# A change to a kernel

A Trainium2 kernel in Tile. Each change is traced through the code before it is run; then its result is given, and at the end why.

## The inputs

From the reference program:

~~~python
D_MODEL = 1024
BATCH = 1
SEQ = 512
DEPTH = 1
HEAD_DIM = 64
HEADS_PER_GROUP = 4
ATTN_PAIRS = ((128, 1), (512, 4), (2048, 16))
N_GROUPS = 3
N_ATTN_HEADS = N_GROUPS * HEADS_PER_GROUP
ATTN_WIDTH = N_ATTN_HEADS * HEAD_DIM
ATTN_OUT_WIDTH = HEADS_PER_GROUP * HEAD_DIM
ATTN_BLOCK = 128
ALIBI_MAX_EXP = 8.0
CONF_WIDTH = 768
CONF_KERNEL = 31
SC_WIDTH = 768
SC_KERNEL = 3
N_BRANCHES = 3
D_FF = 2816
FFN_KERNEL = 3
NORM_EPS = 1e-6
IN_WIDTHS = (ATTN_WIDTH, ATTN_WIDTH, ATTN_WIDTH, CONF_WIDTH, CONF_WIDTH, SC_WIDTH, SC_WIDTH, SC_WIDTH, N_BRANCHES * D_MODEL)
IN_WIDTH = 3 * ATTN_WIDTH + 2 * CONF_WIDTH + 3 * SC_WIDTH + N_BRANCHES * D_MODEL
kernel_name = 'hybrid_dilated_attn_conformer_shortconv_block'
_first_inputs = setup_inputs
_narrow_inputs = setup_inputs
~~~

The reference program's inputs, by name, type and shape:

~~~text
x: float32 [1, 512, 1024]
norm1_g: float32 [1, 1024]
w_in: float32 [1, 1024, 9216]
conf_dw_w: float32 [1, 31, 768]
conf_dw_b: float32 [1, 768]
conf_ln_g: float32 [1, 768]
conf_ln_b: float32 [1, 768]
w_conf_out: float32 [1, 768, 1024]
sc_dw_w: float32 [1, 3, 768]
w_sc_out: float32 [1, 768, 1024]
w_attn_out: float32 [1, 256, 1024]
w_o: float32 [1, 1024, 1024]
norm2_g: float32 [1, 1024]
w_up: float32 [1, 1024, 5632]
ffn_dw_w: float32 [1, 3, 5632]
w_down: float32 [1, 2816, 1024]
final_g: float32 [1024]
~~~

## The kernel

This version passes the check below.

~~~python
from collections import deque
from contextlib import ExitStack
import numpy as np
import concourse.bass as bass
import concourse.tile as tile
from concourse import mybir
from concourse._compat import with_exitstack
F32 = mybir.dt.float32
F32R = mybir.dt.float32r
AF = mybir.ActivationFunctionType
ALU = mybir.AluOpType
AX = mybir.AxisListType
P = 128
D = 1024
S = 512
KD = D // P
HEADS = 4
HD = 64
CONF = 768
KC = CONF // P
CONF_K = 31
DFF = 2816
KF = DFF // P
EPS = 1e-6
NEG = -1e30
N_HEADS_ALL = 12
UNIT = 8
N_UNITS = 1280
QUAD = ("r11", "s1", "s2", "r12", "s3", "s4", "r22")
MID = 1
WARM, WIDE = 16, 256
EVERY = 1
RAW = 3
KEEP = 3
CONV = 1.4
GAP = 2
BUSY, FREE = 2.4, 2.7
QFREE = 1.4
G1, G2 = 0, 8
CW = 16
CB = CW + KC * CONF_K
LG = CB + KC
LB = LG + KC
SW = LB + KC
FW = SW + KC * 3
NPAR = FW + 2 * KF * 3
BRANCHES = (("w_sc_out", 2, KC), ("w_attn_out", 0, 2), ("w_conf_out", 1, KC))
def quad_units(name, pairs):
    return [(name, 2 * i + odd, p[f]) for f, odd in ((0, 0), (0, 1), (1, 0), (1, 1)) for p in pairs for i in range(KD // 2)]
def plan():
    steps = [("n", c) for c in range(54)]
    c = 54
    for name, _, n in BRANCHES:
        for q in range(2):
            steps += [(kind, c) for kind in QUAD]
            c += 4
            if name == "w_sc_out":
                continue
            steps += [("n", c + i) for i in range(n // 2)]
            c += n // 2
    steps += [("n", i) for i in range(c, N_UNITS // UNIT)]
    return steps
def weight_units():
    aw = CONF // P
    a0, g0 = 18, 18 + aw
    b0, c0, x0 = 30, 36, 42
    gate0 = 48
    u = []
    for j in range(KC):
        for k in range(KD):
            u += [("w_in", k, a0 + j), ("w_in", k, g0 + j)]
    for g in range(3):
        for m in (0, 6):
            for p in range(2):
                u += [("w_in", k, m + 2 * g + p) for k in range(KD)]
        if g == 0:
            for k in range(KD):
                u += [("w_in", k, 12 + p) for p in range(2)]
    for k in range(KD):
        u += [("w_in", k, 14 + p) for p in range(4)]
    for j in range(KC):
        for m in (c0, x0, b0):
            u += [("w_in", k, m + j) for k in range(KD)]
    u += [("w_sc_out", k, j) for j in range(KD) for k in range(KC)]
    for name, br, n in BRANCHES:
        for q in range(2):
            c = gate0 + br * KD + 4 * q
            u += quad_units("w_in", [(c, c + 1), (c + 2, c + 3)])
            u += [(name, k, 4 * q + i) for i in range(4) for k in range(n)] if name != "w_sc_out" else []
    for j in range(KD):
        u += [("w_o", k, j) for k in range(KD)]
    for j in range(KF):
        for m in (j, KF + j):
            u += [("w_up", k, m) for k in range(KD)]
    for k in range(KF):
        u += [("w_down", k, c) for c in range(KD)]
    assert len(u) == N_UNITS
    return u
def score_bias():
    slopes = np.exp2(-8.0 * np.arange(1, N_HEADS_ALL + 1, dtype=np.float32) / np.float32(N_HEADS_ALL)).astype(np.float32)
    i = np.arange(P)
    out = np.zeros((4, P, 512), np.float32)
    q, k = i[:, None], np.arange(256)[None, :]
    steps = q + P - k
    ok = (steps >= 0) & (steps <= 128)
    for p in range(2):
        for h in range(2):
            b = np.where(ok, -(slopes[2 * p + h] * steps.astype(np.float32)), np.float32(NEG))
            out[p, :, h * 256 : (h + 1) * 256] = b
    s1 = i[:, None] - i[None, :]
    s2 = s1 // 4
    ok1 = (s1 >= 0) & (s1 <= 128)
    ok2 = (s1 >= 0) & (s2 <= 128) & (s1 % 4 == 0)
    for p in range(2):
        for h in range(2):
            b1 = np.where(ok1, -(slopes[4 + 2 * p + h] * (s1 * 4).astype(np.float32)), np.float32(NEG))
            b2 = np.where(ok2, -(slopes[8 + 2 * p + h] * (s2 * 16).astype(np.float32)), np.float32(NEG))
            out[2 + p, :, h * 256 : h * 256 + 128] = b1
            out[2 + p, :, h * 256 + 128 : (h + 1) * 256] = b2
    return out
def selector():
    s = np.zeros((4, 256), np.float32)
    for h in range(4):
        s[h, (h // 2) * 128 + (h % 2) * 64 : (h // 2) * 128 + (h % 2) * 64 + 64] = 1.0
    return s
@with_exitstack
def trunk(ctx: ExitStack, tc: tile.TileContext, xT, wts, par, bias, sel, ident, fg, out):
    nc = tc.nc
    cp = ctx.enter_context(tc.tile_pool(name="cp", bufs=1))
    wp = ctx.enter_context(tc.tile_pool(name="wp", bufs=3))
    tp = ctx.enter_context(tc.tile_pool(name="tp", bufs=49))
    ap = ctx.enter_context(tc.tile_pool(name="ap", bufs=KC))
    sp = ctx.enter_context(tc.tile_pool(name="sp", bufs=2))
    kp = ctx.enter_context(tc.tile_pool(name="kp", bufs=8))
    psum = ctx.enter_context(ExitStack())
    banks = {}
    def share(**kinds):
        psum.close()
        for n, bufs in kinds.items():
            banks[n] = psum.enter_context(tc.tile_pool(name=f"{n}{bufs}", bufs=bufs, space=bass.MemoryType.PSUM))
    share(ps=8)
    V, A, T = nc.vector, nc.scalar, nc.tensor
    def t512(dt=F32, name="t"):
        return tp.tile([P, S], dt, tag="t", name=name)
    def long_tile(name):
        return ap.tile([P, S + CONF_K - 1], F32, tag="ap", name=name)
    def ps512(name="ps"):
        return banks["ps"].tile([P, 512], F32, tag="ps", name=name)
    steps = plan()
    chunks = {}
    w32s = {}
    quarters = {}
    anchor = [None]
    def w_tile(c, name):
        return wp.tile([P, UNIT * P], F32, tag="w32", name=f"{name}_{c}", bufs=W32)
    def w_load(c, i, load=((0, UNIT * P),)):
        if c not in w32s:
            w32s[c] = w_tile(c, "w32")
        for a, b in load:
            nc.sync.dma_start(w32s[c][:, a:b], wts[i][:, a:b])
        return w32s[c]
    def w_source(c):
        kind, i = steps[c]
        if c in w32s:
            return
        if kind == "n":
            w_load(c, i)
            return
        def quarter(n):
            t = w_tile(c, n)
            nc.sync.dma_start(t, wts[i + ("r11", "r12", "r21", "r22").index(n)])
            quarters[i, n] = t
            return t
        q = lambda n: quarters[i, n]
        sub = lambda o, a, b: V.tensor_tensor(out=o, in0=a, in1=b, op=ALU.subtract)
        if kind in ("r11", "r12"):
            t = quarter(kind)
        elif kind == "s1":
            a, b = quarter("r21"), quarter("r22")
            t = quarters[i, "s"] = w_tile(c, "s")
            nc.gpsimd.tensor_tensor(out=t, in0=a, in1=b, op=ALU.add)
        elif kind == "s2":
            t = q("s")
            sub(t, t, q("r11"))
        elif kind == "s3":
            t = q("r11")
            nc.gpsimd.tensor_tensor(out=t, in0=t, in1=q("r21"), op=ALU.subtract)
        elif kind == "s4":
            t = q("r12")
            sub(t, t, q("s"))
        else:
            t = q("r22")
        w32s[c] = t
    def w_parts(c):
        if c not in chunks:
            chunks[c] = tuple(wp.tile([P, UNIT * P], F32R, tag="w" + n, name=f"w{n}_{c}", bufs=WB) for n in ("hi", "lo"))
        return chunks[c]
    def w_split(c, s):
        hi, lo = (q[:, s] for q in w_parts(c))
        A.copy(hi, w32s[c][:, s])
        anchor[0] = V.tensor_tensor(out=lo, in0=w32s[c][:, s], in1=hi.bitcast(F32), op=ALU.subtract).ins
    WB = 4
    W32 = 6
    AHEAD = 2
    state = {"step": 0, "block": 0, "prepped": 0}
    def ahead(c):
        while state["prepped"] <= min(c + AHEAD, len(steps) - 1):
            p = state["prepped"]
            w_source(p)
            with ExitStack() as order:
                if p == 2:
                    for q in last:
                        order.enter_context(tc.issue_after(q))
                w_split(p, slice(0, UNIT * P))
            if p + 1 < len(steps):
                w_source(p + 1)
            state["prepped"] += 1
    def take(n=1):
        c, o = state["step"], state["block"]
        assert o + n <= UNIT
        ahead(c)
        state["block"] = (o + n) % UNIT
        state["step"] += (o + n) // UNIT
        hi, lo = chunks[c]
        return hi[:, o * P : (o + n) * P], lo[:, o * P : (o + n) * P]
    def mm3(ps, w, x, first, last):
        T.matmul(ps, w[0], x[0], start=first, stop=False)
        T.matmul(ps, w[0], x[1], start=False, stop=False)
        T.matmul(ps, w[1], x[0], start=False, stop=last)
    zero = cp.tile([P, WIDE], F32R, name="zero")
    V.memset(zero.bitcast(F32), 0.0)
    warm = ps512("warm")
    for _ in range(WARM):
        T.matmul(warm[:, :WIDE], zero[:, :P], zero, start=True, stop=True)
    ones32 = cp.tile([P, P], F32, name="ones32")
    V.memset(ones32, 1.0)
    ones = cp.tile([P, P], F32R, name="ones")
    A.copy(ones, ones32)
    par_sb = cp.tile([P, NPAR], F32, name="par_sb")
    def pc(i):
        return par_sb[:, i : i + 1]
    xts = [t512(name=f"xT{k}") for k in range(KD)]
    w_load(0, 0, ((0, 256),))
    nc.sync.dma_start(xts[0], xT[0])
    nc.sync.dma_start(par_sb[:, :CW], par[:, :CW])
    w_load(0, 0, ((256, 1024),))
    for k in range(1, 4):
        nc.sync.dma_start(xts[k], xT[k])
    for h in range(2):
        w_load(1, 1, ((h * 512, h * 512 + 512),))
        for k in range(4 + 2 * h, 6 + 2 * h):
            nc.sync.dma_start(xts[k], xT[k])
    nc.sync.dma_start(par_sb[:, CW:], par[:, CW:])
    state["prepped"] = 2
    ident_sb = cp.tile([P, P], F32, name="ident_sb")
    sel32 = cp.tile([4, 256], F32, name="sel32")
    sel_sb = cp.tile([4, 256], F32R, name="sel_sb")
    last = []
    def split(src, name, hi_scale=None, into=None):
        hi, lo = into or (t512(F32R, name + "h"), t512(F32R, name + "l"))
        if hi_scale is None:
            A.copy(hi, src)
            V.tensor_tensor(out=lo, in0=src, in1=hi.bitcast(F32), op=ALU.subtract)
        else:
            a = A.activation(hi, src, AF.Copy, scale=hi_scale)
            b = V.scalar_tensor_tensor(out=lo, in0=src, scalar=hi_scale, in1=hi.bitcast(F32), op0=ALU.mult, op1=ALU.subtract)
            last[:] = [a.ins, b.ins]
        return hi, lo
    def tt(out, a, b, op):
        V.tensor_tensor(out=out, in0=a, in1=b, op=op)
    def sumup(parts, name):
        acc = t512(name=name + "acc")
        tt(acc, parts[0], parts[1], ALU.add)
        for q in parts[2:]:
            tt(acc, acc, q, ALU.add)
        return split(acc, name + "s")
    def colsum(hi, lo, name):
        ps = ps512(name + "ps")
        T.matmul(ps, ones, hi, start=True, stop=False)
        T.matmul(ps, ones, lo, start=False, stop=True)
        return ps
    def rsqrt_of(ps, n, name):
        a = t512(name=name + "a")
        V.tensor_scalar(out=a, in0=ps, scalar1=1.0 / n, scalar2=EPS, op0=ALU.mult, op1=ALU.add)
        y = t512(name=name + "y")
        A.activation(y, a, AF.Sqrt)
        r = t512(name=name + "r")
        V.reciprocal(out=r, in_=y)
        A.activation(y, r, AF.Square)
        V.scalar_tensor_tensor(out=y, in0=y, scalar=-0.5, in1=a, op0=ALU.mult, op1=ALU.mult)
        V.scalar_tensor_tensor(out=r, in0=y, scalar=1.5, in1=r, op0=ALU.add, op1=ALU.mult)
        return r
    class Queue:
        def __init__(self):
            self.q = deque()
        def add(self, fn, cost=0.7):
            self.q.append((cost, fn))
        credit = 0.0
        def run(self, budget):
            self.credit += budget
            while self.q and self.credit > 0:
                cost, fn = self.q.popleft()
                with tc.issue_after(anchor[0]):
                    fn()
                self.credit -= cost
        def drain(self):
            self.run(1e9)
    due = {}
    now = [0]
    starts = deque()
    def later(n, fn):
        due.setdefault(now[0] + n, []).append(fn)
    def slot():
        slot_(0)
    def slot_(free):
        now[0] += 1
        for fn in due.pop(now[0], ()):
            fn()
        if starts and now[0] % EVERY == 0:
            starts.popleft()()
        conv.run(free or (BUSY if due else FREE))
    xg = []
    for k in range(KD):
        with ExitStack() as order:
            for q in last:
                order.enter_context(tc.issue_after(q))
            w_split(k // 4, slice(k % 4 * 256, (k % 4 + 1) * 256))
            xg.append(split(xts[k], f"xg{k}", pc(G1 + k)))
    box = {}
    def squares():
        sq = []
        for k in range(KD):
            q = t512(name=f"sq{k}")
            A.activation(q, xts[k], AF.Square)
            sq.append(q)
        return sumup(sq, "n1")
    def hn_of(k):
        def fn():
            y = t512(name=f"hy{k}")
            V.scalar_tensor_tensor(out=y, in0=xts[k], scalar=pc(G1 + k), in1=box["r1"], op0=ALU.mult, op1=ALU.mult)
            hn[k] = split(y, f"hn{k}")
        return fn
    hn = [None] * KD
    conv = Queue()
    apad = []
    cacc = [None] * KC
    def conf_in(j, between=None):
        pa, pg = ps512(f"pa{j}"), ps512(f"pg{j}")
        for k in range(KD):
            if between and k == MID:
                between()
            wa, wg = take(), take()
            mm3(pa, wa, xg[k], k == 0, k == KD - 1)
            mm3(pg, wg, xg[k], k == 0, k == KD - 1)
        return pa, pg
    def conf_gate(j, pa, pg):
        r1 = box["r1"]
        g = t512(name=f"cg{j}")
        tt(g, pg, r1, ALU.mult)
        A.activation(g, g, AF.Sigmoid)
        a = long_tile(f"ca{j}")
        V.memset(a[:, : CONF_K - 1], 0.0)
        av = a[:, CONF_K - 1 :]
        tt(av, pa, r1, ALU.mult)
        tt(av, av, g, ALU.mult)
        apad.append(a)
    def conv_tasks(j):
        def first():
            cacc[j] = t512(name=f"cc{j}")
            V.tensor_scalar(out=cacc[j], in0=apad[j][:, 0:512], scalar1=pc(CW + j * CONF_K), scalar2=pc(CB + j), op0=ALU.mult, op1=ALU.add)
        def tap(t):
            return lambda: V.scalar_tensor_tensor(
                out=cacc[j], in0=apad[j][:, t : t + 512], scalar=pc(CW + j * CONF_K + t), in1=cacc[j], op0=ALU.mult, op1=ALU.add
            )
        return [first] + [tap(t) for t in range(1, CONF_K)]
    conf = [None] * KC
    def ln_tasks():
        def mean_sum():
            parts = sumup(cacc, "lm")
            later(2, lambda: mean(parts))
        def mean(parts):
            ps = colsum(*parts, "lm")
            box["mu"] = t512(name="mu")
            A.activation(box["mu"], ps, AF.Copy, scale=1.0 / CONF)
            for i in range(2):
                later(1 + i, lambda i=i: centre(i))
        def centre(i):
            for j in range(3 * i, 3 * i + 3):
                tt(cacc[j], cacc[j], box["mu"], ALU.subtract)
                q = t512(name=f"lq{j}")
                A.activation(q, cacc[j], AF.Square)
                box[f"lq{j}"] = q
            if i == 1:
                later(1, var_sum)
        def var_sum():
            parts = sumup([box[f"lq{j}"] for j in range(KC)], "lv")
            later(2, lambda: var(parts))
        def var(parts):
            box["lr"] = rsqrt_of(colsum(*parts, "lv"), CONF, "lv")
            for i in range(2):
                later(1 + i, lambda i=i: done(i))
        def done(i):
            for j in range(3 * i, 3 * i + 3):
                tt(cacc[j], cacc[j], box["lr"], ALU.mult)
                y = t512(name=f"cy{j}")
                A.activation(y, cacc[j], AF.Silu, scale=pc(LG + j), bias=pc(LB + j))
                conf[j] = split(y, f"cf{j}")
        conv.add(mean_sum, 5)
    def perm(ap):
        return ap.rearrange("p (i c) -> p c i", c=4)
    def qk_tile(name, permuted):
        ps = ps512(name)
        for k in range(KD):
            mm3(ps, take(), hn[k], k == 0, k == KD - 1)
        hi, lo = t512(F32R, name + "h"), t512(F32R, name + "l")
        if permuted:
            v4 = lambda t: t.rearrange("p (c i) -> p c i", c=4)
            A.copy(v4(hi), perm(ps))
            tt(v4(lo), perm(ps), v4(hi.bitcast(F32)), ALU.subtract)
        else:
            A.copy(hi, ps)
            tt(lo, ps, hi.bitcast(F32), ALU.subtract)
        return hi, lo
    def k_blocks(name):
        hi, lo = (kp.tile([P, 1024], F32R, tag="kb", name=name + n) for n in "hl")
        v = lambda q, h: q[h * HD : (h + 1) * HD].rearrange("p (t h i) -> p t h i", t=4, h=2)
        for q in (hi, lo):
            for h in range(2):
                nc.gpsimd.memset(v(q.bitcast(F32), h)[:, :, 1 - h], 0.0)
        ps = ps512(name)
        for k in range(KD):
            mm3(ps, take(), hn[k], k == 0, k == KD - 1)
        for h in range(2):
            src = perm(ps[h * HD : (h + 1) * HD])
            A.copy(v(hi, h)[:, :, h], src)
            tt(v(lo, h)[:, :, h], src, v(hi.bitcast(F32), h)[:, :, h], ALU.subtract)
        return hi, lo
    vt = {}
    U = {}
    stats = {}
    def v_tiles(s, n):
        pss = [ps512(f"pv{s}{t}") for t in range(4)]
        for k in range(KD):
            wh, wl = take(n // P)
            for t in range(4):
                if s == 0:
                    xh, xl = (q[:, t * P : (t + 1) * P] for q in hn[k])
                else:
                    xh, xl = (perm(q)[:, t] for q in hn[k])
                o = pss[t][:, :n]
                T.matmul(o, xh, wh, start=k == 0, stop=False)
                T.matmul(o, xl, wh, start=False, stop=False)
                T.matmul(o, xh, wl, start=False, stop=k == KD - 1)
            if k % (2 if s else 4) == 1 and k < KD - 1:
                slot()
        for t in range(4):
            ps = pss[t]
            hi, lo = t512(F32R, f"v{s}{t}h"), t512(F32R, f"v{s}{t}l")
            A.copy(hi[:, :n], ps[:, :n])
            tt(lo[:, :n], ps[:, :n], hi[:, :n].bitcast(F32), ALU.subtract)
            vt[s, t] = (hi, lo)
        slot()
    def block(s, t, p, qk, nm, l):
        n = 128 if (s == 0 and t == 0) else 256
        sc = t512(name=f"sc{s}{t}{p}")
        scv = sc[:, : 2 * n].rearrange("p (h k) -> p h k", h=2)
        bv = bias_sb[2 * s + p].rearrange("p (h k) -> p h k", h=2)[:, :, 256 - n :]
        qs = slice(t * P, (t + 1) * P)
        def scores(o, x, y):
            T.matmul(o, x[0], y[0], start=True, stop=False)
            T.matmul(o, x[0], y[1], start=False, stop=False)
            T.matmul(o, x[1], y[0], start=False, stop=True)
        if s == 0:
            q, k = qk[0]
            ks = slice(max(t - 1, 0) * P, (t + 1) * P)
            for h in range(2):
                ps = ps512(f"psc{s}{t}{p}{h}")
                rows = slice(h * HD, (h + 1) * HD)
                scores(ps[:, :n], [x[rows, qs] for x in q[p]], [x[rows, ks] for x in k[p]])
                V.scalar_tensor_tensor(out=scv[:, h], in0=ps[:, :n], scalar=HD**-0.5, in1=bv[:, h], op0=ALU.mult, op1=ALU.add)
        else:
            ps = ps512(f"psc{s}{t}{p}")
            for g, (q, k) in enumerate(qk):
                o = ps.rearrange("p (h g i) -> p g h i", h=2, g=2)[:, g]
                scores(o, [x[:, qs] for x in q[p]], [x[:, t * 256 : (t + 1) * 256] for x in k[p]])
            V.scalar_tensor_tensor(out=sc, in0=ps, scalar=HD**-0.5, in1=bias_sb[2 * s + p], op0=ALU.mult, op1=ALU.add)
        c0 = t * 4 + p * 2
        V.tensor_reduce(out=nm[:, c0 : c0 + 2], in_=scv, op=ALU.max, axis=AX.X, negate=True)
        for h in range(2):
            A.activation(scv[:, h], scv[:, h], AF.Exp, bias=nm[:, c0 + h : c0 + h + 1], accum_out=l[:, c0 + h : c0 + h + 1])
        later(GAP, lambda: block_t(s, t, p, n, sc, scv))
    def block_t(s, t, p, n, sc, scv):
        pt = ps512(f"pt{s}{t}{p}")
        nb = n // P
        for h in range(2):
            for b in range(nb):
                T.transpose(pt[:, (b * 2 + h) * P : (b * 2 + h + 1) * P], scv[:, h, b * P : (b + 1) * P], ident_sb)
        w = nb * 256
        hi, lo = t512(F32R, f"pth{s}{t}{p}"), t512(F32R, f"ptl{s}{t}{p}")
        A.copy(hi[:, :w], pt[:, :w])
        tt(lo[:, :w], pt[:, :w], hi[:, :w].bitcast(F32), ALU.subtract)
        later(1, lambda: block_v(s, t, p, nb, hi, lo))
    def block_v(s, t, p, nb, hi, lo):
        po = ps512(f"po{s}{t}{p}")
        for b in range(nb):
            if s == 0:
                vv, co = vt[0, max(t - 1, 0) + b], p * P
            else:
                vv, co = vt[1, t], b * 256 + p * P
            vh, vl = (q[:, co : co + P] for q in vv)
            bs = slice(b * 256, (b + 1) * 256)
            T.matmul(po[:, :256], vh, hi[:, bs], start=b == 0, stop=False)
            T.matmul(po[:, :256], vh, lo[:, bs], start=False, stop=False)
            T.matmul(po[:, :256], vl, hi[:, bs], start=False, stop=b == nb - 1)
        for h in range(2):
            rows = slice(h * HD, (h + 1) * HD)
            if s == 0:
                A.copy(U[s, p][rows, t * P : (t + 1) * P], po[rows, h * P : (h + 1) * P])
            else:
                A.copy(perm(U[s, p][rows])[:, t], po[rows, h * P : (h + 1) * P])
        if (s, t, p) == (1, 3, 1):
            later(1, combine_rows)
    def attn_tasks(s, qk):
        nm = sp.tile([P, 16], F32, tag=f"nm{s}", name=f"nm{s}")
        l = sp.tile([P, 16], F32, tag=f"l{s}", name=f"l{s}")
        stats[s] = (nm, l)
        for p in range(2):
            U[s, p] = t512(name=f"U{s}{p}")
        for t in range(4):
            for p in range(2):
                starts.append(lambda t=t, p=p: block(s, t, p, qk, nm, l))
    oT = [None, None]
    def combine_rows():
        rows = {}
        for i, nm in enumerate(("m", "l")):
            for s in range(2):
                ps = ps512(f"st{nm}{s}")
                for t in range(4):
                    T.transpose(ps[0:4, t * P : (t + 1) * P], stats[s][i][:, t * 4 : (t + 1) * 4], ident_sb)
                r = t512(name=f"row{nm}{s}")[0:4]
                if s == 0:
                    A.copy(r, ps[0:4])
                else:
                    A.copy(perm(r), ps[0:4].rearrange("p (c i) -> p c i", c=4))
                rows[nm, s] = r
        mn = t512(name="mn")[0:4]
        tt(mn, rows["m", 0], rows["m", 1], ALU.min)
        e = {}
        den = t512(name="den")[0:4]
        for s in range(2):
            d = rows["m", s]
            tt(d, mn, d, ALU.subtract)
            A.activation(d, d, AF.Exp)
            e[s] = d
            tt(rows["l", s], rows["l", s], d, ALU.mult)
        tt(den, rows["l", 0], rows["l", 1], ALU.add)
        V.reciprocal(out=den, in_=den)
        f = {}
        for s in range(2):
            tt(e[s], e[s], den, ALU.mult)
            hi, lo = t512(F32R, f"fh{s}")[0:4], t512(F32R, f"fl{s}")[0:4]
            A.copy(hi, e[s])
            tt(lo, e[s], hi.bitcast(F32), ALU.subtract)
            f[s] = (hi, lo)
        for p in range(2):
            later(3 + p, lambda p=p: combine_out(f, p))
    def combine_out(f, p):
        if True:
            for s in range(2):
                ps = ps512(f"F{s}{p}")
                T.matmul(ps, sel_sb[:, p * P : (p + 1) * P], f[s][0], start=True, stop=False)
                T.matmul(ps, sel_sb[:, p * P : (p + 1) * P], f[s][1], start=False, stop=True)
                tt(U[s, p], ps, U[s, p], ALU.mult)
            tt(U[0, p], U[0, p], U[1, p], ALU.add)
            oT[p] = split(U[0, p], f"oT{p}")
    short = [None] * KC
    def sc_in(j):
        pt = []
        for n in "cxb":
            ps = ps512(f"p{n}{j}")
            for k in range(KD):
                mm3(ps, take(), hn[k], k == 0, k == KD - 1)
            slot()
            pt.append(ps)
            if n == "c":
                c = t512(name=f"sc_c{j}")
                A.copy(c, ps)
            elif n == "x":
                tt(c, ps, c, ALU.mult)
                y = t512(name=f"sc_y{j}")
                A.activation(y, c, AF.Copy, scale=pc(SW + 3 * j + 2))
                for t in (1, 0):
                    d = 2 - t
                    V.scalar_tensor_tensor(
                        out=y[:, d:], in0=c[:, : 512 - d], scalar=pc(SW + 3 * j + t), in1=y[:, d:], op0=ALU.mult, op1=ALU.add
                    )
            else:
                tt(y, ps, y, ALU.mult)
                short[j] = split(y, f"sh{j}")
    HALF = S // 2
    def x_sums(y, k):
        x = {n: tuple(q[:, h * HALF : (h + 1) * HALF] for q in hn[2 * k + i]) for n, i, h in (("b11", 0, 0), ("b21", 1, 0), ("b22", 1, 1))}
        b11, b12, b21, b22 = (y[i][:, h * HALF : (h + 1) * HALF] for i in range(2) for h in range(2))
        hi, lo = (kp.tile([P, 4 * HALF], F32R, tag="kb", name=f"xs{k}{n}") for n in "hl")
        G = nc.gpsimd
        for g in range(2):
            t = t512(name=f"xt{k}{g}")
            u, v = t[:, :HALF], t[:, HALF:]
            if g == 0:
                G.tensor_tensor(out=u, in0=b12, in1=b11, op=ALU.subtract)
                G.tensor_tensor(out=v, in0=b22, in1=u, op=ALU.subtract)
                t2 = v
            else:
                G.tensor_tensor(out=u, in0=b22, in1=b12, op=ALU.subtract)
                G.tensor_tensor(out=v, in0=b21, in1=t2, op=ALU.subtract)
            o = slice(g * S, (g + 1) * S)
            A.copy(hi[:, o], t)
            G.tensor_tensor(out=lo[:, o], in0=t, in1=hi[:, o].bitcast(F32), op=ALU.subtract)
        for i, n in enumerate(("t1", "t2", "t3", "t4")):
            x[n] = tuple(q[:, i * HALF : (i + 1) * HALF] for q in (hi, lo))
        return x
    def hn_sums(k):
        y = []
        for i in range(2):
            t = t512(name=f"hs{k}{i}")
            hi, lo = hn[2 * k + i]
            nc.gpsimd.tensor_tensor(out=t, in0=hi.bitcast(F32), in1=lo.bitcast(F32), op=ALU.add)
            y.append(t)
        xs[k] = x_sums(y, k)
    xs = [None] * (KD // 2)
    def quad(x, name, done):
        def product(bank, n, fresh=False):
            assert state["block"] == 0
            c = state["step"]
            ahead(c)
            state["step"] += 1
            hi, lo = chunks[c]
            for p in range(2):
                o = bank[:, p * HALF : (p + 1) * HALF]
                for k in range(KD // 2):
                    b = slice((p * 4 + k) * P, (p * 4 + k + 1) * P)
                    xh, xl = x[k][n]
                    T.matmul(o, hi[:, b], xh, start=fresh and p == k == 0, stop=False, skip_group_check=True)
                    T.matmul(o, hi[:, b], xl, start=False, stop=False, skip_group_check=True)
                    T.matmul(o, lo[:, b], xh, start=False, stop=k == KD // 2 - 1, skip_group_check=True)
        a = ps512(name + "a")
        product(a, "b11", True)
        b = banks["qb"].tile([P, S], F32, tag="qb", name=name + "b")
        if not box.get("marked"):
            T.matmul(b, zero[:, :P], hn[0][0], start=True, stop=True)
            box["marked"] = True
        A.copy(b, a)
        c = banks["qc"].tile([P, S], F32, tag="qc", name=name + "c")
        product(c, "t1", True)
        p5 = t512(name=name + "p")
        A.copy(p5, c)
        slot_(QFREE)
        product(b, "t2")
        tt(c, b, p5, ALU.add)
        product(a, "b21")
        done(0, 0, a)
        slot_(QFREE)
        product(b, "t3")
        tt(p5, b, p5, ALU.add)
        done(1, 1, p5)
        product(c, "b22")
        done(0, 1, c)
        slot_(QFREE)
        product(b, "t4")
        done(1, 0, b)
    got = {}
    def factors():
        box["r1"] = rsqrt_of(colsum(*parts, "n1"), D, "n1")
        for i in range(2):
            conf_gate(i, *got[i])
    for j in range(KC):
        got[j] = conf_in(j, factors if j == 2 else None)
        if j == 0:
            parts = squares()
        if j < 2:
            continue
        conf_gate(j, *got[j])
        for k in {2: (0, 1), 3: (2, 3, 4), 4: (5, 6, 7), 5: ()}[j]:
            hn_of(k)()
        if j % 2 == 1:
            for i in (0, 2) if j == 3 else (4,):
                for a, b in zip(conv_tasks(i), conv_tasks(i + 1)):
                    conv.add(a)
                    conv.add(b)
        conv.run(CONV)
    ln_tasks()
    nc.sync.dma_start(ident_sb, ident)
    nc.sync.dma_start(sel32, sel)
    A.copy(sel_sb, sel32)
    bias_sb = []
    for i in range(4):
        t = t512(name=f"bias{i}")
        nc.sync.dma_start(t, bias[i])
        bias_sb.append(t)
    def qk_pair(g):
        out = []
        for m in "qk":
            o = []
            for p in range(2):
                o.append(k_blocks(f"kb{g}{p}") if m == "k" and g else qk_tile(f"{m}{g}{p}", g > 0))
                slot()
            out.append(o)
        return out
    qk0 = qk_pair(0)
    v_tiles(0, 256)
    attn_tasks(0, [qk0])
    qk12 = [qk_pair(1), qk_pair(2)]
    v_tiles(1, 512)
    attn_tasks(1, qk12)
    for j in range(KC):
        sc_in(j)
        if j >= 3:
            hn_sums(j - 3)
    mixed = [None] * KD
    def gates(q, br):
        g = [[t512(name=f"sg{q}{br}{p}{f}") for f in range(2)] for p in range(2)]
        def done(f, h, src):
            for p in range(2):
                A.activation(g[p][f][:, h * HALF : (h + 1) * HALF], src[:, p * HALF : (p + 1) * HALF], AF.Sigmoid)
        quad(xs, f"gt{q}{br}", done)
        return [g[p][f] for p in range(2) for f in range(2)]
    def merge(j, br, g):
        ps = ps512(f"mo{j}{br}")
        x = {0: oT, 1: conf, 2: short}[br]
        assert None not in x
        for k in range(len(x)):
            mm3(ps, take(), x[k], k == 0, k == len(x) - 1)
        if g is None:
            mixed[j] = t512(name=f"mx{j}")
            A.copy(mixed[j], ps)
            return
        tt(g, ps, g, ALU.mult)
        if True:
            tt(mixed[j], mixed[j], g, ALU.add)
        if br == BRANCHES[-1][1]:
            mixed[j] = split(mixed[j], f"mx{j}")
    for j in range(KD):
        merge(j, 2, None)
        slot()
        if j == 1:
            hn_sums(KD // 2 - 1)
    share(ps=6, qb=1, qc=1)
    def scale(q, g):
        for i in range(4):
            nc.gpsimd.tensor_tensor(out=mixed[4 * q + i], in0=mixed[4 * q + i], in1=g[i], op=ALU.mult)
    for name, br, n in BRANCHES:
        for q in range(2):
            g = gates(q, br)
            slot()
            if br == 2:
                later(1, lambda q=q, g=g: scale(q, g))
                continue
            for i in range(4):
                merge(4 * q + i, br, g[i])
                if n > 2:
                    slot()
    assert not due
    xr = []
    for k in range(KD):
        t = t512(name=f"xr{k}")
        nc.sync.dma_start(t, xT[k])
        xr.append(t)
    xg2 = []
    sq2 = []
    x1 = []
    for j in range(KD):
        ps = ps512(f"wo{j}")
        for k in range(KD):
            mm3(ps, take(), mixed[k], k == 0, k == KD - 1)
        tt(xr[j], ps, xr[j], ALU.add)
        x1.append(xr[j])
        xg2.append(split(xr[j], f"xh{j}", pc(G2 + j)))
        q = t512(name=f"s2{j}")
        A.activation(q, xr[j], AF.Square)
        sq2.append(q)
        if j == 1:
            acc2 = t512(name="acc2")
            tt(acc2, sq2[0], sq2[1], ALU.add)
        elif j > 1:
            tt(acc2, acc2, q, ALU.add)
    h2 = [None] * KD
    x1t = [[None, None] for _ in range(4)]
    n2s = split(acc2, "n2s")
    def norm2():
        hi, lo = n2s
        ps = ps512("n2ps")
        T.matmul(ps, ones, hi, start=True, stop=False)
        T.matmul(ps, ones, lo, start=False, stop=True)
        box["r2"] = rsqrt_of(ps, D, "n2")
    def h2_of(k):
        y = t512(name=f"h2y{k}")
        V.scalar_tensor_tensor(out=y, in0=x1[k], scalar=pc(G2 + k), in1=box["r2"], op0=ALU.mult, op1=ALU.mult)
        h2[k] = split(y, f"h2{k}")
    def x1_rows(t, hf):
        ps = ps512(f"xt{t}{hf}")
        for i in range(4):
            T.transpose(ps[:, i * P : (i + 1) * P], x1[hf * 4 + i][:, t * P : (t + 1) * P], ident_sb)
        o = t512(name=f"x1t{t}{hf}")
        A.copy(o, ps)
        x1t[t][hf] = o
    ff = [None] * KF
    def up_mm(j, m, x):
        ps = ps512(f"up{m}{j}")
        for k in range(KD):
            mm3(ps, take(), x[k], k == 0, k == KD - 1)
        return ps
    def up_conv(j, m, ps, raw):
        w = FW + 3 * (m * KF + j)
        c = t512(name=f"uc{m}{j}")
        if raw:
            u = t512(name=f"uu{m}{j}")
            tt(u, ps, box["r2"], ALU.mult)
            ps = u
        A.activation(c, ps, AF.Copy, scale=pc(w + 2))
        for t in (1, 0):
            d = 2 - t
            V.scalar_tensor_tensor(out=c[:, d:], in0=ps[:, : 512 - d], scalar=pc(w + t), in1=c[:, d:], op0=ALU.mult, op1=ALU.add)
        return c
    def f_split(k):
        if k < 8:
            both = kp.tile([P, 1024], F32R, tag="kb", name=f"fb{k}")
            parts[k] = split(ff[k], None, into=(both[:, :512], both[:, 512:]))
        else:
            parts[k] = split(ff[k], f"fh{k}")
    parts = {}
    for j in range(KF):
        raw = j < RAW
        pss = []
        for m in range(2):
            pss.append(up_mm(j, m, xg2 if raw else h2))
            if j == m == 0:
                norm2()
                for k in range(KD):
                    h2_of(k)
        cs = [up_conv(j, m, pss[m], raw) for m in range(2)]
        A.activation(cs[0], cs[0], AF.Silu)
        f = t512(name=f"ff{j}") if j >= KC else long_tile(f"ff{j}")[:, :S]
        tt(f, cs[0], cs[1], ALU.mult)
        ff[j] = f
        if j == KF - 2:
            for k in range(3):
                f_split(k)
        if RAW <= j < RAW + 8:
            x1_rows((j - RAW) // 2, (j - RAW) % 2)
    fg_sb = [t512(name=f"fg{h}") for h in range(2)]
    for h in range(2):
        nc.sync.dma_start(fg_sb[h], fg[:, h * 512 : (h + 1) * 512].broadcast_to([P, 512]))
    base = state["step"]
    assert state["block"] == 0
    def wd(k):
        ahead(base + k)
        return chunks[base + k]
    acc = {}
    share(ps=8)
    def down(k, t, halves=(0, 1)):
        fh, fl = (q[:, t * P : (t + 1) * P] for q in parts[k])
        for h in halves:
            if k == 0:
                acc[t, h] = ps512(f"dn{t}{h}")
            o = acc[t, h]
            wh, wl = (q[:, h * 512 : (h + 1) * 512] for q in wd(k))
            T.matmul(o, fh, wh, start=k == 0, stop=False)
            T.matmul(o, fl, wh, start=False, stop=False)
            T.matmul(o, fh, wl, start=False, stop=k == KF - 1)
    def rows_of(t, sums):
        a = sp.tile([P, 1], F32, tag="fa", name=f"fa{t}")
        r = sp.tile([P, 1], F32, tag="fr", name=f"fr{t}")
        z = sp.tile([P, 1], F32, tag="fz", name=f"fz{t}")
        tt(a, sums[0], sums[1], ALU.add)
        V.tensor_scalar(out=a, in0=a, scalar1=1.0 / D, scalar2=EPS, op0=ALU.mult, op1=ALU.add)
        A.activation(z, a, AF.Sqrt)
        V.reciprocal(out=r, in_=z)
        tt(z, r, r, ALU.mult)
        V.scalar_tensor_tensor(out=z, in0=z, scalar=-0.5, in1=a, op0=ALU.mult, op1=ALU.mult)
        V.scalar_tensor_tensor(out=r, in0=z, scalar=1.5, in1=r, op0=ALU.add, op1=ALU.mult)
        return r
    def residual(t, h):
        q = x1t[t][h]
        tt(q, acc[t, h], q, ALU.add)
        ss = sp.tile([P, 1], F32, tag=f"ss{h}", name=f"ss{t}{h}")
        junk = t512(name=f"jk{t}{h}")
        A.activation(junk, q, AF.Square, accum_out=ss)
        return ss
    def finish(t, sums):
        y = x1t[t]
        nc.gpsimd.tensor_tensor(out=y[0], in0=y[0], in1=fg_sb[0], op=ALU.mult)
        r = rows_of(t, sums)
        V.scalar_tensor_tensor(out=y[1], in0=y[1], scalar=r, in1=fg_sb[1], op0=ALU.mult, op1=ALU.mult)
        A.activation(y[0], y[0], AF.Copy, scale=r)
        for h in range(2):
            nc.sync.dma_start(out[t * P : (t + 1) * P, h * 512 : (h + 1) * 512], y[h])
    for k in range(3, KF):
        f_split(k)
    for t in ((0, 1), (2, 3)):
        for k in range(2):
            for i in t:
                down(k, i)
    for k in range(2, KF - KEEP):
        for t in range(4):
            down(k, t)
    for t in range(4):
        sums = []
        for h in range(2):
            for k in range(KF - KEEP, KF):
                down(k, t, (h,))
            sums.append(residual(t, h))
        finish(t, sums)
def pack_weights(a):
    mats = {n: a[n][0] for n in ("w_in", "w_conf_out", "w_sc_out", "w_attn_out", "w_o", "w_up", "w_down")}
    units = weight_units()
    out = np.empty((N_UNITS // UNIT, P, UNIT, P), np.float32)
    for i, (m, k, c) in enumerate(units):
        out[i // UNIT, :, i % UNIT, :] = mats[m][k * P : (k + 1) * P, c * P : (c + 1) * P]
    return out.reshape(N_UNITS // UNIT, P, UNIT * P)
def pack_params(a):
    def rows(v):
        return np.asarray(v).reshape(-1, P).T
    def taps(w):
        k, c = w.shape
        return np.transpose(w.reshape(k, c // P, P), (2, 1, 0)).reshape(P, -1)
    cols = [
        rows(a["norm1_g"][0]),
        rows(a["norm2_g"][0]),
        taps(a["conf_dw_w"][0]),
        rows(a["conf_dw_b"][0]),
        rows(a["conf_ln_g"][0]),
        rows(a["conf_ln_b"][0]),
        taps(a["sc_dw_w"][0]),
        taps(a["ffn_dw_w"][0]),
    ]
    return np.ascontiguousarray(np.concatenate(cols, axis=1))
def kernel(**inputs):
    import concourse.bacc as bacc
    from concourse.bass_utils import run_bass_kernel_spmd
    a = {k: np.asarray(v) for k, v in inputs.items()}
    arrays = {
        "xT": np.ascontiguousarray(a["x"][0].T).reshape(KD, P, S),
        "wts": pack_weights(a),
        "par": pack_params(a),
        "bias": score_bias(),
        "sel": selector(),
        "ident": np.eye(P, dtype=np.float32),
        "fg": np.ascontiguousarray(a["final_g"]).reshape(1, D),
    }
    nc = bacc.Bacc("TRN2", target_bir_lowering=False, num_devices=1)
    args = [nc.dram_tensor(n, v.shape, F32, kind="ExternalInput").ap() for n, v in arrays.items()]
    out = nc.dram_tensor("out", (S, D), F32, kind="ExternalOutput").ap()
    with tile.TileContext(nc) as tc:
        trunk(tc, *args, out)
    r = run_bass_kernel_spmd(nc, [arrays], core_ids=[0])
    return r.results[0]["out"].reshape(1, S, D)
~~~

## The check

Each version is built for the chip and then run in the instruction-level simulator with its race detector on. The run must end, and the outputs must be finite and agree with the reference within bounds. A version can fail by a data race, a semaphore race, a deadlock, NaN or inf, wrong values, a read of memory that it has not written, or a refusal by the build. The simulator fills memory that was never written with NaN and refuses most reads of bytes that still belong to an earlier tile. Tile gives a tile its slot at its first write; tiles of one tag take their slots in the order in which the code first writes them, while other ready work may be reordered; a deadlock over slots is found when the kernel is built.

## Change 1, to the kernel above

~~~diff
--- before.py
+++ after.py
@@ -32,10 +32,10 @@
 EVERY = 1
 RAW = 3
 KEEP = 3
-CONV = 1.4
+CONV = 2.2
 GAP = 2
-BUSY, FREE = 2.4, 2.7
-QFREE = 1.4
+BUSY, FREE = 3.2, 3.7
+QFREE = 0.7
 G1, G2 = 0, 8
 CW = 16
 CB = CW + KC * CONF_K
@@ -129,6 +129,7 @@
     cp = ctx.enter_context(tc.tile_pool(name="cp", bufs=1))
     wp = ctx.enter_context(tc.tile_pool(name="wp", bufs=3))
     tp = ctx.enter_context(tc.tile_pool(name="tp", bufs=49))
+    early = ctx.enter_context(ExitStack())
     ap = ctx.enter_context(tc.tile_pool(name="ap", bufs=KC))
     sp = ctx.enter_context(tc.tile_pool(name="sp", bufs=2))
     kp = ctx.enter_context(tc.tile_pool(name="kp", bufs=8))
@@ -139,6 +140,7 @@
         for n, bufs in kinds.items():
             banks[n] = psum.enter_context(tc.tile_pool(name=f"{n}{bufs}", bufs=bufs, space=bass.MemoryType.PSUM))
     share(ps=8)
+    ep = early.enter_context(tc.tile_pool(name="ep", bufs=4))
     V, A, T = nc.vector, nc.scalar, nc.tensor
     def t512(dt=F32, name="t"):
         return tp.tile([P, S], dt, tag="t", name=name)
@@ -150,6 +152,7 @@
     chunks = {}
     w32s = {}
     quarters = {}
+    late = {}
     anchor = [None]
     def w_tile(c, name):
         return wp.tile([P, UNIT * P], F32, tag="w32", name=f"{name}_{c}", bufs=W32)
@@ -177,14 +180,14 @@
             t = quarter(kind)
         elif kind == "s1":
             a, b = quarter("r21"), quarter("r22")
-            t = quarters[i, "s"] = w_tile(c, "s")
-            nc.gpsimd.tensor_tensor(out=t, in0=a, in1=b, op=ALU.add)
+            t = quarters[i, "s"] = late["s"].tile([P, UNIT * P], F32, tag="s", name=f"s_{c}")
+            V.tensor_tensor(out=t, in0=a, in1=b, op=ALU.add)
         elif kind == "s2":
             t = q("s")
             sub(t, t, q("r11"))
         elif kind == "s3":
             t = q("r11")
-            nc.gpsimd.tensor_tensor(out=t, in0=t, in1=q("r21"), op=ALU.subtract)
+            sub(t, t, q("r21"))
         elif kind == "s4":
             t = q("r12")
             sub(t, t, q("s"))
@@ -195,13 +198,20 @@
         if c not in chunks:
             chunks[c] = tuple(wp.tile([P, UNIT * P], F32R, tag="w" + n, name=f"w{n}_{c}", bufs=WB) for n in ("hi", "lo"))
         return chunks[c]
+    def by_dma(c):
+        return steps[c][0] == "n" and 3 <= c < ADD_UNTIL
     def w_split(c, s):
         hi, lo = (q[:, s] for q in w_parts(c))
         A.copy(hi, w32s[c][:, s])
+        if by_dma(c):
+            anchor[0] = A.activation(lo, hi.bitcast(F32), AF.Copy, scale=-1.0).ins
+            nc.gpsimd.dma_start(lo, wts[steps[c][1]], accum_op=ALU.add)
+            return
         anchor[0] = V.tensor_tensor(out=lo, in0=w32s[c][:, s], in1=hi.bitcast(F32), op=ALU.subtract).ins
     WB = 4
-    W32 = 6
-    AHEAD = 2
+    W32 = 4
+    AHEAD = 3
+    ADD_UNTIL = steps.index(("n", 160 - 22 - 44 - 8)) + 8
     state = {"step": 0, "block": 0, "prepped": 0}
     def ahead(c):
         while state["prepped"] <= min(c + AHEAD, len(steps) - 1):
@@ -602,7 +612,7 @@
         x = {n: tuple(q[:, h * HALF : (h + 1) * HALF] for q in hn[2 * k + i]) for n, i, h in (("b11", 0, 0), ("b21", 1, 0), ("b22", 1, 1))}
         b11, b12, b21, b22 = (y[i][:, h * HALF : (h + 1) * HALF] for i in range(2) for h in range(2))
         hi, lo = (kp.tile([P, 4 * HALF], F32R, tag="kb", name=f"xs{k}{n}") for n in "hl")
-        G = nc.gpsimd
+        G = V
         for g in range(2):
             t = t512(name=f"xt{k}{g}")
             u, v = t[:, :HALF], t[:, HALF:]
@@ -624,7 +634,7 @@
         for i in range(2):
             t = t512(name=f"hs{k}{i}")
             hi, lo = hn[2 * k + i]
-            nc.gpsimd.tensor_tensor(out=t, in0=hi.bitcast(F32), in1=lo.bitcast(F32), op=ALU.add)
+            tt(t, hi.bitcast(F32), lo.bitcast(F32), ALU.add)
             y.append(t)
         xs[k] = x_sums(y, k)
     xs = [None] * (KD // 2)
@@ -694,7 +704,7 @@
     A.copy(sel_sb, sel32)
     bias_sb = []
     for i in range(4):
-        t = t512(name=f"bias{i}")
+        t = ep.tile([P, S], F32, tag="bias", name=f"bias{i}")
         nc.sync.dma_start(t, bias[i])
         bias_sb.append(t)
     def qk_pair(g):
@@ -739,6 +749,8 @@
             tt(mixed[j], mixed[j], g, ALU.add)
         if br == BRANCHES[-1][1]:
             mixed[j] = split(mixed[j], f"mx{j}")
+    early.close()
+    late["s"] = ctx.enter_context(tc.tile_pool(name="late", bufs=2))
     for j in range(KD):
         merge(j, 2, None)
         slot()
@@ -747,7 +759,7 @@
     share(ps=6, qb=1, qc=1)
     def scale(q, g):
         for i in range(4):
-            nc.gpsimd.tensor_tensor(out=mixed[4 * q + i], in0=mixed[4 * q + i], in1=g[i], op=ALU.mult)
+            tt(mixed[4 * q + i], mixed[4 * q + i], g[i], ALU.mult)
     for name, br, n in BRANCHES:
         for q in range(2):
             g = gates(q, br)
~~~

### Trace

1. Hunks in order.
 - `CONV`, `BUSY, FREE` rise and `QFREE` falls, so conv tasks move to other slots of the code.
 - Stack `early` holds pool `ep` (tag `bias`, 4 x 2 KiB).
 - Dict `late`: the `s` tile moves from tag `w32` to pool `late` (2 x 4 KiB). The s1 and s3 arithmetic moves to the Vector engine.
 - `by_dma`: lo = -hi on the Scalar engine, then an accumulating gpsimd DMA from `wts`.
 - `W32` goes 6→4, `AHEAD` 2→3, and `ADD_UNTIL` is new.
 - `x_sums`, `hn_sums` and `scale` move from GpSimd to Vector.
 - Bias tiles leave tag `t`. `early.close()` and pool `late` come before the merge loop.

2. Space. tp 49 x 2048 = 100352. ap 6 tiles of 2168 bytes, about 13056 padded. w32 4 x 4096 = 16384. hi/lo 8 x 4096 = 32768. kp 32768. cp about 6088. sp about 832. ep or late 8192. The sum is 210440, against about 208 KiB. The old sum had 8192 more in w32 and no ep or late, so it was equal. It fits.

3. Is `late["s"]` set before its first use? Units before w_sc_out: 96+112+32+144 = 384, that is chunks 0..47. The last `take` of `sc_in` calls `ahead(47)`, which preps to 50 and sources 51. Step 55 (`s1`) is sourced with p=54, at c=51, inside the merge loop. The pool exists by then.

4. Are all bias readers traced before `early.close()`? Slots: qk_pair(0) 4, v_tiles(0) 3 (total 7), qk12 8 (15), v_tiles(1) 4 (19), sc_in 18 (37). Blocks of s=0 start at slots 8..15 and of s=1 at 20..27. All come before the close after slot 37. `ep` was opened last in SBUF, so it closes from the top.

5. w32 with 4 slots: r11, r21, r22 and r12 live together. r12 takes the slot of step 53. Step 61 is written after split 60, when r11 and r21 are done. No cycle. `s` lives from s1 to s4, one per quad, with two buffers.

6. hi/lo with WB=4, AHEAD=3: `ahead(c)` writes c+3 into the slot of c-1. In the down phase `down(1,0)` asks for base+4 before `down(0,2)` has read base+0. The split of base+4 waits for those matmuls. They need only parts[0], base+0 and free banks (8 accumulators), so this stalls without a cycle. The KEEP tail holds three chunks, which fits.

7. Accumulating DMA: the skill's DMA page puts both accumulate and cast on GpSimd (SWDGE). The destination is F32R and the source F32, so it casts. Order: the Scalar write of lo, the DMA, then matmul reads, all tracked on one tile. Step indices: ("n",86) starts w_o, so `ADD_UNTIL` ends after its 8 chunks, and the DRAM index comes from `steps[c][1]`, which is right. Whether the source is rounded before the add is not printed, and the Trainium skill does not say. A small doubt about values remains.

8. Vector replacements: all operands are SBUF, same shapes, and legal. The s1 result is split before s2 overwrites it, because `w_source(p + 1)` follows `w_split(p)`.

9. Budgets: when does `mean_sum` run now? The conv tasks cost 186 x 0.7 = 130.2. Four `conv.run(CONV)` give 8.8. Slots 1..7 FREE: +25.9 = 34.7. Slots 8..17 have `due` non-empty: +32 = 66.7. Slots 18, 19 FREE: 74.1. Starts run 20..27, with block_t 29, block_v 30, combine_rows 31 and combine_out 34 and 35, so 20..34 are BUSY: +48 = 122.1. Slot 35: 125.8. Slot 36: 129.5. Slot 37: 133.2, above 130.2. `mean_sum` therefore runs in slot 37, the last of `sc_in(5)`.

10. The chain follows: mean 39, centre(0) 40, centre(1) 41, var_sum 42, var 44, done 45 and 46. The merge loop's slots are 38..45, with slot 38+j after merge(j). In the old constants: 5.6+18.9+24+5.4+36 = 89.9 at slot 34, plus 11 x 2.7 = 119.6 at slot 45, so `mean_sum` came after the merge loop, when `short` was already dead.

11. Does tag `t` (49 slots) hold the new overlap? At slot 42, after merge(4), tiles with later readers are:
 - hn hi/lo 16: quads read b11 from even tiles, b21 and b22 from odd ones, both hi and lo.
 - short hi/lo 12, read until merge(7).
 - cacc 6, read by `done`.
 - oT 4, read by merges of branch 0.
 - mixed[0..4], 5.
 - lq0..lq5, 6, read by `sumup` in var_sum.

 The sum is 49. mu is released after centre(1), the bias tiles are in `ep`, and the U, v, q and row tiles are finished. `sumup` then does `acc = t512(...)` and `tt(acc, parts[0], parts[1], ALU.add)`, a fiftieth tile, while all six lq are live.

12. Can anything free a slot before acc is written? lq0 and lq1 wait for the acc add itself. cacc waits for `done`, which depends on var_sum. hn, oT and mixed have readers only in the later gates, branch merges and w_o. Only `short` could be freed by the Tensor engine running ahead through merges 5, 6 and 7, whose weights need no `t` tile.

13. Do merges 5..7 get their banks? mo52 and mo62 do; they leave `A.copy(mixed[j], ps)` blocked behind acc in tag `t`. Slot 44 comes after merge(6) and traces `colsum(*parts, "lv")`, which takes the next `ps` tile `lvps`. mo72 of merge(7) comes after it in the same tag, and first writes of a tag keep code order. `lvps` needs the split of acc, so mo72 cannot be written before acc.

14. The cycle: acc waits for a `t` slot; `short` is released only after merge(7); merge(7)'s bank waits behind `lvps`; `lvps` waits for acc. Spare banks do not help, since the order of first writes blocks it.

15. Weighing: the slot cycle rests on fixed trace counts and holds on every schedule, and it would be met in the build. The margin is exactly one tile (50 against 49), so a miscounted lifetime is the main way out. The rounding of the accumulating DMA is a lesser, later risk. The forecast is a slot deadlock found when the kernel is built.

Verdict before the run: it deadlocks (chance of passing: 14 in 100).

### Result

The version deadlocked.

~~~text
DeadlockException: Deadlock detected!
Tile lvacc_3091 (needed by I-3092, InstTensorTensor from kernel.py::280) is waiting for a slot of tag 't' of pool 'tp' (bufs=49); all of that tag's slots are held by cc0_544, cc1_546, cc2_1220, cc3_1222, cc4_2042, cc5_2108, hn0h_445, hn0l_446, hn1h_451, hn1l_452, hn2h_528, hn2l_529, hn3h_534, hn3l_535, hn4h_540, hn4l_541, hn5h_626, hn5l_627, hn6h_632, hn6l_633, hn7h_638, hn7l_639, lq0_3022, lq1_3025, lq2_3028, lq3_3052, lq4_3055, lq5_3058, mx0_2942, mx1_2970, mx2_3019, mx3_3049, mx4_3089, oT0h_2724, oT0l_2725, oT1h_2795, oT1l_2796, sh0h_1972, sh0l_1973, sh1h_2186, sh1l_2187, sh2h_2386, sh2l_23 [cut]
Tile r21_62_3373 (needed by I-3374, InstDMACopy from kernel.py::174) is waiting for a slot of tag 'w32' of pool 'wp' (bufs=4); all of that tag's slots are held by r11_54_3011, r11_61_3341, r12_57_3144, r22_55_3067.
Tile whi_57_3223 (needed by I-3225, InstTensorCopy from kernel.py::205) is waiting for a slot of tag 'whi' of pool 'wp' (bufs=4); all of that tag's slots are held by whi_53_3006, whi_54_3061, whi_55_3108, whi_56_3140.
If the tiles on a line above must be live at the same time, raise bufs= for their tag or give some of them another tag.
  line 965, in kernel: with tile.TileContext(nc) as tc:
~~~

## Trying a fix

Steps 11 to 14 found this. `lvacc_3091` is `sumup`'s accumulator at slot 42. The holders with `bufs=49` are step 11's tiles, and the cut tail likely names the remaining `sh` tiles. `whi_57_3223` waits on merge(7)'s chunk, `whi_53_3006`. Tag `t` needs a fiftieth slot.

~~~diff
--- before.py
+++ after.py
@@ -129,5 +129,5 @@
     cp = ctx.enter_context(tc.tile_pool(name="cp", bufs=1))
     wp = ctx.enter_context(tc.tile_pool(name="wp", bufs=3))
-    tp = ctx.enter_context(tc.tile_pool(name="tp", bufs=49))
+    tp = ctx.enter_context(tc.tile_pool(name="tp", bufs=50))
     early = ctx.enter_context(ExitStack())
     ap = ctx.enter_context(tc.tile_pool(name="ap", bufs=KC))
~~~

`lvacc` gets slot 50, and its adds free six `lq` tiles. With every `short` tile still held, mx5 and mx6 plus the variance split make 47, the three `rsqrt_of` tiles 48, and mx7 at most 49. Space rises from about 210440 to about 212488 bytes, under about 212,800. Padding of `cp` adds only a few dozen. The accumulating DMA's rounding, never reached so far, is the main remaining risk. Chance of passing: 80 in 100.

The patched version passed the check.

The pass confirms the cause: one more slot in tag `t` lets the build finish ordering, with nothing else changed. It does not prove that each hunk is safe alone, and the patched version was not run on a chip. The patch cures the fault for the check. It adds no order and gives up no part of the change, only 2048 bytes per partition. Lower `BUSY` and `FREE` would also move the chain, but would take part of the change back.

## Why change 1 failed

The check's description gives the deciding rule: a tile gets its slot at its first write, and within a tag those writes keep the order of the code. A scratch tile can therefore stand in front of the work that would free its slot. Before the change the smaller budgets protected these lines, because the variance chain began only after the merge loop had finished with `short`.

On a chip. The build stops while the instructions are being ordered, so no program exists and nothing reaches a chip.

The trace in hindsight. The forecast was right. Step 11 decided it, and the pass with `bufs=50` bears out step 15's margin of one tile. Steps 9 and 10 recount correctly. One sentence of step 5 is false as timing: it has step 61 written after split 60, when r11 is done. The message shows `r11_61` holding a `w32` slot while `r11_54` is still held and `whi_57` still waits, so that load was placed before split 60. It follows split 60 only in the code, and step 5's finding of no cycle does not rest on it. The `lvps` link in steps 13 and 14 is likely, since the message names no PSUM tile. Step 7's doubt about rounding is settled for the simulator's bounds, because the patched version keeps the accumulating DMA. The same pass bears out that the pools fit, as step 2 says, even with one more tile in `tp`, and the conclusions of steps 3 to 6 and 8.

To carry over. When budgets that pace queued work are changed, recompute the slot where each queued chain now begins and recount the live tiles of the shared tag there, scratch included, against its `bufs`.
